# A change to a kernel

A Trainium2 kernel in Tile. Each change is traced through the code before it is run; then its result is given, and at the end why.

## The inputs

From the reference program:

~~~python
D_MODEL = 1024
BATCH = 1
SEQ = 256
DEPTH = 2
D_MIX = D_MODEL
D_POOL = D_MIX // 2
D_HGRN = D_MIX - D_POOL
POOL_WINDOWS = (2, 4, 8, 16)
N_POOL_GROUPS = len(POOL_WINDOWS)
POOL_GROUP_DIM = D_POOL // N_POOL_GROUPS
HGRN_HEADS = 4
HGRN_HEAD_DIM = D_HGRN // HGRN_HEADS
CHUNK = 64
D_IN = D_POOL + 4 * D_HGRN
D_FF = ((8 * D_MODEL // 3 + 127) // 128) * 128
ALPHA = (2.0 * DEPTH) ** 0.25
BETA = (8.0 * DEPTH) ** -0.25
LN_EPS = 1e-5
RMS_EPS = 1e-6
kernel_name = "macaron_pool_hgrn2_deepnorm_hybrid"
_drawn_inputs = setup_inputs
def setup_inputs(seed: int = 0) -> dict:
    key = jax.random.key(seed)
    ks = jax.random.split(key, 16)
    nrm = jax.random.normal
    f32 = jnp.float32
    x = nrm(ks[0], (BATCH, SEQ, D_MODEL), f32)
    w_in = nrm(ks[1], (DEPTH, D_MODEL, D_IN), f32) * D_MODEL ** -0.5
    pool_w = nrm(ks[2], (DEPTH, N_POOL_GROUPS, POOL_GROUP_DIM, POOL_GROUP_DIM), f32) * POOL_GROUP_DIM ** -0.5
    pool_scale = 1.0 + 0.02 * nrm(ks[3], (DEPTH, D_POOL), f32)
    lb_param = 0.5 * nrm(ks[4], (DEPTH, D_HGRN), f32)
    hgrn_norm_g = 1.0 + 0.02 * nrm(ks[5], (DEPTH, HGRN_HEAD_DIM), f32)
    w_out = nrm(ks[6], (DEPTH, D_MIX, D_MODEL), f32) * (D_MIX ** -0.5 * BETA)
    ffn1_gate = nrm(ks[7], (DEPTH, D_MODEL, D_FF), f32) * D_MODEL ** -0.5
    ffn1_up = nrm(ks[8], (DEPTH, D_MODEL, D_FF), f32) * D_MODEL ** -0.5
    ffn1_down = nrm(ks[9], (DEPTH, D_FF, D_MODEL), f32) * (D_FF ** -0.5 * BETA)
    ffn2_gate = nrm(ks[10], (DEPTH, D_MODEL, D_FF), f32) * D_MODEL ** -0.5
    ffn2_up = nrm(ks[11], (DEPTH, D_MODEL, D_FF), f32) * D_MODEL ** -0.5
    ffn2_down = nrm(ks[12], (DEPTH, D_FF, D_MODEL), f32) * (D_FF ** -0.5 * BETA)
    ln_g = 1.0 + 0.02 * nrm(ks[13], (DEPTH, 3, D_MODEL), f32)
    ln_b = 0.02 * nrm(ks[14], (DEPTH, 3, D_MODEL), f32)
    return {"x": x, "w_in": w_in, "pool_w": pool_w, "pool_scale": pool_scale, "lb_param": lb_param,
            "hgrn_norm_g": hgrn_norm_g, "w_out": w_out, "ffn1_gate": ffn1_gate, "ffn1_up": ffn1_up,
            "ffn1_down": ffn1_down, "ffn2_gate": ffn2_gate, "ffn2_up": ffn2_up, "ffn2_down": ffn2_down,
            "ln_g": ln_g, "ln_b": ln_b}
def setup_inputs(seed=0):
    import zlib
    import numpy as np
    out = dict(_drawn_inputs(seed))
    spreads = {}
    factors = {'pool_scale': 8.0, 'hgrn_norm_g': 8.0}
    for name, (base, spread) in spreads.items():
        noise = np.random.default_rng([zlib.crc32(name.encode()), seed]).standard_normal(out[name].shape)
        drawn = base * np.exp(spread * noise) if base else spread * noise
        out[name] = __import__('jax').numpy.asarray(drawn.astype(out[name].dtype))
    for name, factor in factors.items():
        out[name] = (out[name] * factor).astype(out[name].dtype)
    return out
~~~

## The kernel

This version passes the check below.

~~~python
from contextlib import ExitStack
import numpy as np
import concourse.bass as bass
import concourse.tile as tile
from concourse import mybir
from concourse.masks import make_identity
from concourse._compat import with_exitstack
F32 = mybir.dt.float32
F32R = mybir.dt.float32r
U8 = mybir.dt.uint8
AF = mybir.ActivationFunctionType
ALU = mybir.AluOpType
PSUM = bass.MemoryType.PSUM
P = 128
D = 1024
S = 256
DEPTH = 2
KT = D // P
DFF = 2816
GW = 256
NG = DFF // GW
NB = 5
NH = 4
ET = 1024
ALPHA = (2.0 * DEPTH) ** 0.25
LN_EPS = 1e-5
RMS_EPS = 1e-6
LEVELS = (128, 64, 32, 16, 8, 4, 2)
WINDOWS = (2, 4, 8, 16)
WOUT_ORDER = (4, 5, 6, 7, 0, 1, 2, 3)
TINY = 2.0 ** -60
NEG = -1e30
RAW, NW, NX, ND = 5, 8, 2, 6
BEHIND = 400
PINNED = 4
class Later:
    def __init__(self):
        self.clock, self.count, self.queue = 0, 0, []
    def __call__(self, slots, fn):
        self.queue.append((self.clock + slots, self.count, fn))
        self.count += 1
    def run(self, until):
        while self.queue:
            item = min(self.queue, key=lambda q: q[:2])
            if item[0] > until:
                return
            self.queue.remove(item)
            item[2]()
    def tick(self):
        self.clock += 1
        self.run(self.clock)
    def wait(self, ready):
        while not ready():
            item = min(self.queue, key=lambda q: q[:2])
            self.queue.remove(item)
            item[2]()
@with_exitstack
def trunk(ctx: ExitStack, tc: tile.TileContext, t, out: bass.AP):
    nc = tc.nc
    pool = lambda name, bufs, **kw: ctx.enter_context(tc.tile_pool(name=name, bufs=bufs, **kw))
    cp = pool("const", 1)
    rawp = pool("raw", RAW)
    wp = pool("w", NW)
    xp = pool("x", 3)
    xtp = pool("xt", 3)
    sp = pool("small", 2)
    gbp = pool("gb", 1)
    psa = pool("psa", 4, space=PSUM)
    psg = pool("psg", 2, space=PSUM)
    pst = pool("pst", 2, space=PSUM)
    ctx.enter_context(tc.manual_schedule(engines={mybir.EngineType.PE}))
    later = Later()
    def scoped(name):
        p = tc.tile_pool(name=name, bufs=1, side="right", reuse_waits="tile")
        return p, p.__enter__()
    def mm3(ps, lh, ll, wh, wl, start, stop):
        nc.tensor.matmul(ps, lh, wh, start=start, stop=False)
        nc.tensor.matmul(ps, lh, wl, start=False, stop=False)
        nc.tensor.matmul(ps, ll, wh, start=False, stop=stop)
        later.tick()
    def halves(dst_h, dst_l, src):
        nc.scalar.copy(dst_h, src)
        return nc.vector.tensor_tensor(dst_l, src, dst_h.bitcast(F32), ALU.subtract)
    pinned = [0]
    class Weight:
        def __init__(self, src, ring, bufs, cuts=1):
            self.src, self.ring, self.bufs, self.cuts = src, ring, bufs, cuts
            self.uses = 2
            self.parts = None
            stream.append(self)
        def load(self):
            p = wp if self.ring == "w" else scope[0]
            older = rings.setdefault(self.ring, []) if p else None
            if p is None or len(older) >= self.bufs and older[-self.bufs].uses:
                return False
            older.append(self)
            raw = rawp.tile([P, ET], F32, name="raw")
            wh = p.tile([P, ET], F32R, name=self.ring + "h", bufs=self.bufs)
            wl = p.tile([P, ET], F32R, name=self.ring + "l", bufs=self.bufs)
            for c in range(self.cuts):
                cs = slice(c * ET // self.cuts, (c + 1) * ET // self.cuts)
                nc.sync.dma_start(raw[:, cs], self.src[:, cs])
                ins = halves(wh[:, cs], wl[:, cs], raw[:, cs])
                if pinned[0]:
                    tc.keep_in_program_order(ins)
            pinned[0] = max(0, pinned[0] - 1)
            self.parts = (wh, wl)
            return True
        def used(self):
            self.uses -= 1
            if not self.uses:
                advance()
    stream, rings, scope, position = [], {}, [None], [0]
    def advance():
        with tc.high_priority(offset=-BEHIND):
            while position[0] < len(stream) and stream[position[0]].load():
                position[0] += 1
    def open_ffn():
        guard, scope[0] = scoped("ffn")
        advance()
        return guard
    def close_ffn(guard):
        scope[0] = None
        for ring in ("x", "d"):
            rings.pop(ring, None)
        guard.__exit__(None, None, None)
    x, xT = [None, None], [None, None]
    class Transposed:
        def __init__(self, nat, slots):
            self.h = xtp.tile([P, KT, P], F32R, name="xth")
            self.l = xtp.tile([P, KT, P], F32R, name="xtl")
            self.nat, self.done = nat, 0
            for n in slots:
                later(n, self.part)
        def part(self):
            c = self.done
            pt = pst.tile([P, 4, P], F32, name="pt")
            for k in range(4):
                nc.tensor.transpose(pt[:, k, :], self.nat[:, (4 * c + k) * P:(4 * c + k + 1) * P], ident)
            halves(self.h[:, 4 * c:4 * c + 4, :], self.l[:, 4 * c:4 * c + 4, :], pt)
            self.done = c + 1
    def project(hf, ps, ws):
        xt = xT[hf]
        for kt in range(KT):
            later.wait(lambda: xt.done > kt // 4)
            wh, wl = ws[kt // 2].parts
            cs = slice((kt % 2) * 512, (kt % 2) * 512 + 512)
            mm3(ps, xt.h[:, kt, :], xt.l[:, kt, :], wh[:, cs], wl[:, cs], kt == 0, kt == KT - 1)
            if kt % 2:
                ws[kt // 2].used()
    def load_x(hf):
        x[hf] = xp.tile([P, D], F32, name="x")
        for c in range(2):
            cs = slice(c * 512, c * 512 + 512)
            nc.sync.dma_start(x[hf][:, cs], t["x"][hf * P:(hf + 1) * P, cs])
    nc.scalar.preload_act_table_set("silu_and_others")
    load_x(0)
    ident = cp.tile([P, P], F32, name="ident")
    make_identity(nc, ident)
    neghalf = cp.tile([P, NH], F32, name="neghalf")
    nc.gpsimd.memset(neghalf, -0.5)
    cumM = cp.tile([P, 9, P], F32R, name="cumM")
    masks = cp.tile([P, 896], U8, name="masks")
    dmask = cp.tile([P, 512], U8, name="dmask")
    bands = cp.tile([P, 3, 4, P], F32, name="bands")
    pscale = cp.tile([P, DEPTH, 4], F32, name="pscale")
    la = cp.tile([P, 512], F32, name="la")
    lm = cp.tile([P, 512], F32, name="lm")
    def load_consts():
        for j in range(2):
            n = 4 + j
            cm = rawp.tile([P, n, P], F32, name="raw", padded_shape=[P, 5, P])
            nc.sync.dma_start(cm, t["cumM"][:, 4 * j:4 * j + n, :])
            nc.scalar.copy(cumM[:, 4 * j:4 * j + n, :], cm)
        for dst, src, n in ((masks, t["masks"], 896), (dmask, t["dmask"], 512)):
            st = rawp.tile([P, n], F32, name="raw")
            nc.sync.dma_start(st, src)
            nc.vector.tensor_copy(dst, st)
        nc.sync.dma_start(bands, t["bands"])
        nc.sync.dma_start(pscale, t["pscale"])
    def load_gb(l, i):
        g = gbp.tile([P, D], F32, name="lng")
        b = gbp.tile([P, D], F32, name="lnb")
        nc.sync.dma_start(g, t["ln_g"][l, i:i + 1, :].to_broadcast([P, D]))
        nc.sync.dma_start(b, t["ln_b"][l, i:i + 1, :].to_broadcast([P, D]))
        return g, b
    def layer_norm(hf, accs, scale, gb, slots, last=False):
        z = xp.tile([P, D], F32, name="x")
        st = sp.tile([P, 2, 6], F32, name="st")
        mv = sp.tile([P, 2], F32, name="mv")
        rs = sp.tile([P, 1], F32, name="rs")
        for c in range(2):
            cs = slice(c * 512, c * 512 + 512)
            nc.vector.scalar_tensor_tensor(z[:, cs], accs[c], scale, x[hf][:, cs], ALU.mult, ALU.add)
            nc.vector.bn_stats(st[:, c, :], z[:, cs])
        nc.vector.bn_aggr(mv, st.rearrange("p a b -> p (a b)"))
        nc.vector.tensor_scalar_add(rs, mv[:, 1:2], LN_EPS / ALPHA ** 2)
        nc.gpsimd.tensor_tensor(rs, rs, neghalf[:, 0:1], ALU.pow)
        for c in range(2):
            cs = slice(c * 512, c * 512 + 512)
            nc.vector.scalar_tensor_tensor(z[:, cs], z[:, cs], mv[:, 0:1], gb[0][:, cs], ALU.subtract, ALU.mult)
            nc.vector.scalar_tensor_tensor(z[:, cs], z[:, cs], rs, gb[1][:, cs], ALU.mult, ALU.add)
            if last:
                nc.sync.dma_start(out[hf * P:(hf + 1) * P, cs], z[:, cs])
        x[hf] = z
        pinned[0] = PINNED
        if not last:
            xT[hf] = Transposed(z, slots)
    class FFN:
        def __init__(self, l, w, ln_i, first=False, last=False):
            gu, dn = t["gu"][l, w], t["dn"][l, w]
            self.first, self.last = first, last
            self.slots = ((17, 19), (16, 18) if w else (13, 14))
            self.accs = [None, None]
            self.gw, self.dw, self.ht = {}, {}, {}
            self.ln = (l, ln_i)
            self.gb = None
            for g in range(NG):
                self.gw[g] = []
                for kq in range(4):
                    extra = (4 * g + kq) % (NW + NX) >= NW
                    self.gw[g].append(Weight(gu[g, kq], *(("x", NX) if extra else ("w", NW)),
                                             2 if first and g == 0 else 1))
                for n in {0: [] if not first else [0], 1: [1] if first else [0, 1]}.get(g, [g]):
                    self.dw[n] = [Weight(dn[2 * n + i], "d", ND) for i in range(2)]
        def G(self, g, hf):
            ps = psg.tile([P, 2 * GW], F32, name="gu")
            project(hf, ps, self.gw[g])
            sil = scope[0].tile([P, GW], F32, name="sil", bufs=2)
            hn = scope[0].tile([P, GW], F32, name="hn", bufs=2)
            nc.scalar.activation(sil, ps[:, 0:GW], AF.Silu)
            nc.vector.tensor_tensor(hn, sil, ps[:, GW:2 * GW], ALU.mult)
            later(6, lambda: self.T(g, hf, hn))
        def T(self, g, hf, hn):
            pt = pst.tile([P, 2, P], F32, name="pt")
            for i in range(2):
                nc.tensor.transpose(pt[:, i, :], hn[:, i * P:(i + 1) * P], ident)
            hth = scope[0].tile([P, 2, P], F32R, name="hth", bufs=3)
            htl = scope[0].tile([P, 2, P], F32R, name="htl", bufs=3)
            halves(hth, htl, pt)
            self.ht[g, hf] = (hth, htl)
        def D(self, g, hf):
            later.wait(lambda: (g, hf) in self.ht)
            hth, htl = self.ht[g, hf]
            if g == 0:
                self.accs[hf] = [psa.tile([P, 512], F32, name="acc") for _ in range(2)]
            if g == 4 and hf == 0:
                self.gb = load_gb(*self.ln)
                if self.first:
                    load_consts()
            dw = [w.parts for w in self.dw[g]]
            for c in range(2):
                cs = slice(c * 512, c * 512 + 512)
                for i in range(2):
                    mm3(self.accs[hf][c], hth[:, i, :], htl[:, i, :], dw[i][0][:, cs], dw[i][1][:, cs],
                        g == 0 and i == 0, g == NG - 1 and i == 1)
            for w in self.dw[g]:
                w.used()
            if g == NG - 1:
                layer_norm(hf, self.accs[hf], 0.5 / ALPHA, self.gb, self.slots[hf], self.last)
        def run(self):
            G, D = self.G, self.D
            G(0, 0)
            if self.first:
                G(0, 1)
                D(0, 0)
                G(1, 0)
                D(0, 1)
                G(2, 0)
                D(1, 0)
            else:
                G(1, 0)
                D(0, 0)
                G(0, 1)
                D(1, 0)
                G(2, 0)
                D(0, 1)
            G(1, 1)
            D(2, 0)
            for s in range(3, NG - 1):
                G(s, 0)
                D(s - 2, 1)
                G(s - 1, 1)
                D(s, 0)
            G(NG - 1, 0)
            G(NG - 2, 1)
            D(NG - 1, 0)
            G(NG - 1, 1)
            for g in range(NG - 3, NG):
                D(g, 1)
    def lower_bounds():
        pr = rawp.tile([P, 2, 512], F32, name="raw")
        for i in range(2):
            nc.sync.dma_start(pr[:, i, :], t["lb"][i:i + 1, :].to_broadcast([P, 512]))
        p0, p1 = pr[:, 0, :], pr[:, 1, :]
        m, r = la, lm
        nc.vector.tensor_tensor(m, p0, p1, ALU.max)
        for p in (p0, p1):
            nc.vector.tensor_tensor(p, p, m, ALU.subtract)
            nc.scalar.activation(p, p, AF.Exp)
        nc.vector.tensor_tensor(m, p0, p1, ALU.add)
        nc.vector.reciprocal(r, m)
        for p in (p0, p1):
            nc.vector.tensor_tensor(p, p, r, ALU.mult)
        nc.vector.tensor_tensor(p1, p0, p1, ALU.add)
        nc.vector.tensor_tensor(p1, p1, p0, ALU.subtract)
        nc.vector.tensor_scalar(p0, p1, -1.0, 1.0, ALU.mult, ALU.add)
        for dst, v in ((m, p1), (r, p0)):
            nc.vector.tensor_scalar_max(dst, v, TINY)
            nc.scalar.activation(dst, dst, AF.Ln)
            nc.vector.tensor_scalar(v, v, 0.0, NEG, ALU.is_le, ALU.mult)
            nc.vector.tensor_tensor(dst, dst, v, ALU.add)
    def log_sigmoid(dst, src, tmp):
        nc.scalar.activation(tmp, src, AF.Abs)
        nc.scalar.activation(tmp, tmp, AF.Exp, scale=-1.0)
        nc.scalar.activation(tmp, tmp, AF.Ln, bias=1.0)
        nc.vector.scalar_tensor_tensor(dst, src, 0.0, tmp, ALU.min, ALU.subtract)
    class Mixer:
        def __init__(self, l):
            self.l = l
            self.win = [[Weight(t["win"][l, b, kq], "w", NW) for kq in range(4)] for b in range(NB)]
            self.wout = {kt: Weight(t["wout"][l, kt], "w", NW) for kt in WOUT_ORDER}
        def run(self):
            mixer(self.l, self.win, self.wout)
    def mixer(l, win, wout):
        guard, mp = scoped("mix")
        def block(b, hf):
            ps = psg.tile([P, 512], F32, name="gu")
            project(hf, ps, win[b])
            return ps
        ps_f0 = block(0, 0)
        tc.keep_in_program_order(nc.scalar.preload_act_table_set("natural_log_exp_and_others"))
        pw = mp.tile([P, 4, P], F32, name="pw")
        nc.sync.dma_start(pw, t["pw"][l])
        gn = mp.tile([P, P], F32, name="gn")
        nc.sync.dma_start(gn, t["gn"][l:l + 1, :].to_broadcast([P, P]))
        lf, kn, qn, v, sg, u, mt = ([None, None] for _ in range(7))
        kT, qT, A256, Pm, P01 = [None, None], [None, None], [None, None], [None, None], [None]
        def mixed(hf):
            mt[hf] = (xtp.tile([P, KT, P], F32R, name="xth"), xtp.tile([P, KT, P], F32R, name="xtl"))
            return mt[hf]
        def post_f(hf, ps):
            f = mp.tile([P, 512], F32, name="tA", bufs=2)
            nc.scalar.copy(f, ps)
            tmp = mp.tile([P, 512], F32, name="tB", bufs=2)
            ls = mp.tile([P, 512], F32, name="tC", bufs=2)
            log_sigmoid(ls, f, tmp)
            if l > 0:
                nc.vector.tensor_tensor(ls, ls, lm, ALU.add)
            kn[hf] = mp.tile([P, 512], F32, name="kn")
            nc.vector.tensor_tensor(f, ls, f, ALU.subtract)
            nc.scalar.activation(kn[hf], f, AF.Exp)
            if l > 0:
                nc.vector.tensor_tensor(tmp, ls, la, ALU.subtract)
                nc.vector.tensor_tensor(ls, ls, la, ALU.max)
                nc.scalar.activation(tmp, tmp, AF.Abs)
                nc.scalar.activation(tmp, tmp, AF.Exp, scale=-1.0)
                nc.scalar.activation(tmp, tmp, AF.Ln, bias=1.0)
                nc.vector.tensor_tensor(ls, ls, tmp, ALU.add)
            lh = mp.tile([P, 512], F32R, name="lh", bufs=2)
            ll = mp.tile([P, 512], F32R, name="ll", bufs=2)
            halves(lh, ll, ls)
            lf[hf] = (lh, ll)
            def go():
                kT[hf] = flip(kn[hf], "kT")
            later(13, go)
        def flip(nat, name):
            pt = pst.tile([P, NH, P], F32, name="pt")
            for h in range(NH):
                nc.tensor.transpose(pt[:, h, :], nat[:, h * P:(h + 1) * P], ident)
            o = mp.tile([P, NH, P], F32, name=name, bufs=2)
            nc.vector.tensor_copy(o, pt)
            return o
        def post_q(hf, ps):
            A256[hf] = mp.tile([P, NH, P], F32, name=f"A{hf}")
            q = mp.tile([P, 512], F32, name="tA", bufs=2)
            nc.scalar.activation(q, ps, AF.Copy, scale=float(P) ** -0.5)
            def go():
                qT[hf] = flip(q, "qT")
                later(5, lambda: diagonal(hf))
                lag = 3 + 6 * l
                for h in range(NH):
                    later(lag + 2 * h, lambda h=h: decays(hf, h))
                later(lag + 8, lambda: grams(hf, 0))
                later(lag + 13, lambda: grams(hf, 1))
                if hf == 1:
                    later(lag + 17, cross)
            later(4, go)
        def diagonal(hf):
            Pm[hf] = mp.tile([P, NH, P], F32, name="Pm", bufs=2)
            nc.gpsimd.memset(Pm[hf], 0.0)
            pd = psa.tile([P, NH, P], F32, name="acc")
            for h in range(NH):
                nc.tensor.matmul(pd[:, h, :], kT[hf][:, h, :], qT[hf][:, h, :], start=True, stop=True)
            nc.vector.copy_predicated(Pm[hf], dmask.rearrange("p (h t) -> p h t", h=NH), pd)
        Es = [[None, None], [None, None]]
        def order(hf):
            return ([0, 1, 2, 3, 5, 6, 7], 4) if hf == 0 else ([0, 1, 2, 3, 4, 5, 6], 7)
        def decays(hf, h):
            lh, ll = lf[hf]
            hp, j = h // 2, h % 2
            if j == 0:
                Es[hf][hp] = mp.tile([P, 2, 8, P], F32, name="E", bufs=2)
            E = Es[hf][hp]
            hs = slice(h * P, (h + 1) * P)
            for c in range(2):
                pe = psa.tile([P, 4, P], F32, name="acc")
                m0 = 4 * c + c * hf
                nc.tensor.matmul(pe, lh[:, hs], cumM[:, m0:m0 + 4, :], start=True, stop=False)
                nc.tensor.matmul(pe, ll[:, hs], cumM[:, m0:m0 + 4, :], start=False, stop=True)
                nc.scalar.activation(E[:, j, 4 * c:4 * c + 4, :], pe, AF.Exp)
            if j == 0:
                return
            pairs = slice(2 * hp, 2 * hp + 2)
            idx, x256 = order(hf)
            for i in range(7):
                B = LEVELS[i]
                half = B // 2
                view = lambda a: a.rearrange("p j (n b) -> p j n b", b=B)
                e = view(E[:, :, idx[i], :])
                for src, sl in ((kT, slice(0, half)), (qT, slice(half, B))):
                    s_ = view(src[hf][:, pairs, :])
                    nc.vector.tensor_tensor(e[:, :, :, sl], e[:, :, :, sl], s_[:, :, :, sl], ALU.mult)
            nc.vector.tensor_tensor(A256[hf][:, pairs, :], E[:, :, x256, :],
                                    (kT if hf == 0 else qT)[hf][:, pairs, :], ALU.mult)
        def grams(hf, hp):
            E = Es[hf][hp]
            pairs = slice(2 * hp, 2 * hp + 2)
            idx, x256 = order(hf)
            for n in range(0, 7, 4):
                ps = psa.tile([P, 4, 2, 64], F32, name="acc")
                levels = range(n, min(n + 4, 7))
                view = lambda a, B: a.rearrange("p j (n b) -> p j n b", b=B)
                for i in levels:
                    B = LEVELS[i]
                    e = view(E[:, :, idx[i], :], B)
                    for j in range(2):
                        nc.tensor.matmul(ps[:, i - n, j, :], E[:, j, idx[i], :], e[:, j, :, B // 2:B],
                                         start=True, stop=True)
                for i in levels:
                    B = LEVELS[i]
                    nc.vector.copy_predicated(
                        view(Pm[hf][:, pairs, :], B)[:, :, :, B // 2:B],
                        masks[:, i * P:(i + 1) * P].rearrange("p (j n b) -> p j n b", j=2, b=B // 2),
                        ps[:, i - n].rearrange("p j (n b) -> p j n b", b=B // 2))
        def cross():
            px = psa.tile([P, NH, P], F32, name="acc")
            for h in range(NH):
                nc.tensor.matmul(px[:, h, :], A256[0][:, h, :], A256[1][:, h, :], start=True, stop=True)
            P01[0] = mp.tile([P, NH, P], F32, name="P01")
            nc.scalar.copy(P01[0], px)
        def post_v(hf, ps):
            v[hf] = mp.tile([P, 512], F32, name="v", bufs=2)
            nc.scalar.copy(v[hf], ps)
        def post_g(hf, ps):
            g = mp.tile([P, 512], F32, name="tA", bufs=2)
            nc.scalar.copy(g, ps)
            tmp = mp.tile([P, 512], F32, name="tB", bufs=2)
            s_ = mp.tile([P, 512], F32, name="sg", bufs=2)
            log_sigmoid(s_, g, tmp)
            nc.scalar.activation(s_, s_, AF.Exp)
            nc.vector.tensor_tensor(s_, s_, g, ALU.mult)
            for h in range(NH):
                nc.gpsimd.tensor_tensor(s_[:, h * P:(h + 1) * P], s_[:, h * P:(h + 1) * P], gn, ALU.mult)
            sg[hf] = s_
            later(7, lambda: output(hf))
        def output(hf):
            po = psa.tile([P, NH, P], F32, name="acc")
            for h in range(NH):
                hs = slice(h * P, (h + 1) * P)
                nc.tensor.matmul(po[:, h, :], Pm[hf][:, h, :], v[hf][:, hs], start=True, stop=hf == 0)
                if hf == 1:
                    nc.tensor.matmul(po[:, h, :], P01[0][:, h, :], v[0][:, hs], start=False, stop=True)
            sq = mp.tile([P, NH, P], F32, name="tB", bufs=2)
            nc.scalar.activation(sq, po, AF.Square)
            ms = sp.tile([P, NH], F32, name="ms")
            nc.vector.tensor_reduce(ms, sq, mybir.AxisListType.X, ALU.add)
            nc.vector.tensor_scalar(ms, ms, 1.0 / P, RMS_EPS, ALU.mult, ALU.add)
            nc.gpsimd.tensor_tensor(ms, ms, neghalf, ALU.pow)
            y = mp.tile([P, NH, P], F32, name="y", bufs=2)
            for h in range(NH):
                nc.vector.scalar_tensor_tensor(y[:, h, :], po[:, h, :], ms[:, h:h + 1],
                                               sg[hf][:, h * P:(h + 1) * P], ALU.mult, ALU.mult)
            def go():
                mixed(hf)
                pt = pst.tile([P, NH, P], F32, name="pt")
                for h in range(NH):
                    nc.tensor.transpose(pt[:, h, :], y[:, h, :], ident)
                halves(mt[hf][0][:, 4:8, :], mt[hf][1][:, 4:8, :], pt)
                ready[hf].add(1)
            later(9, go)
        ready = [set(), set()]
        def post_u(hf, ps):
            u[hf] = mp.tile([P, 512], F32, name="u", bufs=2)
            nc.scalar.copy(u[hf], ps)
            def pooled():
                pp = pst.tile([P, 4, P], F32, name="pt")
                for g in range(4):
                    gs = slice(g * P, (g + 1) * P)
                    if hf == 0:
                        nc.tensor.matmul(pp[:, g, :], u[0][:, gs], bands[:, 0, g, :], start=True, stop=True)
                    else:
                        nc.tensor.matmul(pp[:, g, :], u[1][:, gs], bands[:, 1, g, :], start=True, stop=False)
                        nc.tensor.matmul(pp[:, g, :], u[0][:, gs], bands[:, 2, g, :], start=False, stop=True)
                pl = mp.tile([P, 4, P], F32, name="tB", bufs=2)
                nc.scalar.copy(pl, pp)
                later(5, lambda: mapped(pl))
            def mapped(pl):
                py = pst.tile([P, 4, P], F32, name="pt")
                for g in range(4):
                    nc.tensor.matmul(py[:, g, :], pw[:, g, :], pl[:, g, :], start=True, stop=True)
                yt = mp.tile([P, 4, P], F32, name="tC", bufs=2)
                for g in range(4):
                    nc.vector.tensor_scalar_mul(yt[:, g, :], py[:, g, :], pscale[:, l, g:g + 1])
                halves(mt[hf][0][:, 0:4, :], mt[hf][1][:, 0:4, :], yt)
                ready[hf].add(0)
            later(5, pooled)
        post_f(0, ps_f0)
        post_q(0, block(1, 0))
        post_f(1, block(0, 1))
        post_q(1, block(1, 1))
        for b, post in ((2, post_v), (3, post_g), (4, post_u)):
            for hf in range(2):
                post(hf, block(b, hf))
        if l == 0:
            lower_bounds()
        gb = load_gb(l, 1)
        for hf in range(2):
            accs = [psa.tile([P, 512], F32, name="acc") for _ in range(2)]
            for n, kt in enumerate(WOUT_ORDER):
                later.wait(lambda: kt // 4 in ready[hf])
                wh, wl = wout[kt].parts
                for c in range(2):
                    cs = slice(c * 512, c * 512 + 512)
                    mm3(accs[c], mt[hf][0][:, kt, :], mt[hf][1][:, kt, :], wh[:, cs], wl[:, cs],
                        n == 0, n == KT - 1)
                wout[kt].used()
            layer_norm(hf, accs, 1.0 / ALPHA, gb, (16, 18) if hf else (13, 15))
        guard.__exit__(None, None, None)
    phases = []
    for l in range(DEPTH):
        phases += [FFN(l, 0, 0, first=l == 0), Mixer(l), FFN(l, 1, 2, last=l == DEPTH - 1)]
    with tc.manual_schedule(engines={mybir.EngineType.Activation, mybir.EngineType.DVE}):
        xT[0] = Transposed(x[0], (0, 0))
        later.run(0)
        guard, scope[0] = scoped("ffn")
        for w in phases[0].gw[0]:
            w.load()
    position[0] = 4
    load_x(1)
    xT[1] = Transposed(x[1], (5, 7))
    advance()
    for n, phase in enumerate(phases):
        if isinstance(phase, Mixer):
            close_ffn(guard)
            phase.run()
            guard = open_ffn()
        else:
            phase.run()
    close_ffn(guard)
def _constants():
    i = np.arange(P)
    s, tt = i[:, None], i[None, :]
    cum = np.zeros((P, 9, P), np.float32)
    masks = np.zeros((P, 7, 2, 64), np.float32)
    mats = []
    for n, B in enumerate(LEVELS):
        mid = (tt // B) * B + B // 2
        second = tt >= mid
        mats.append(np.where(second, (s >= mid) & (s <= tt), (s > tt) & (s < mid)))
        ok = (s // B == tt // B) & (s % B < B // 2) & (tt % B >= B // 2)
        cols = i[(i % B) >= B // 2]
        masks[:, n, :, :] = ok[:, None, cols]
    after, upto = s > tt, s <= tt
    for n, m in enumerate(mats[:4] + [after] + mats[4:] + [upto]):
        cum[:, n] = m
    dmask = np.broadcast_to(np.eye(P, dtype=np.float32)[:, None, :], (P, 4, P)).reshape(P, 512)
    bands = np.zeros((P, 3, 4, P), np.float32)
    for g, w in enumerate(WINDOWS):
        near = (s <= tt) & (tt - s < w)
        eye = (s == tt).astype(np.float32)
        bands[:, 0, g] = near / np.minimum(tt + 1, w).astype(np.float32) - eye
        bands[:, 1, g] = near / np.float32(w) - eye
        bands[:, 2, g] = (tt + P - s < w) / np.float32(w)
    return cum, masks.reshape(P, 896), dmask, bands
def _layout(inputs):
    a = {k: np.asarray(v) for k, v in inputs.items()}
    def gu(gate, up):
        both = np.stack([gate, up], axis=2).reshape(DEPTH, KT // 2, 2, P, 2, NG, GW)
        return both.transpose(0, 5, 1, 3, 2, 4, 6).reshape(DEPTH, NG, KT // 2, P, ET)
    w_in = a["w_in"].reshape(DEPTH, KT // 2, 2, P, NB, 512)[:, :, :, :, [2, 1, 3, 4, 0]]
    cum, masks, dmask, bands = _constants()
    return {
        "x": a["x"].reshape(S, D),
        "gu": np.stack([gu(a["ffn1_gate"], a["ffn1_up"]), gu(a["ffn2_gate"], a["ffn2_up"])], axis=1),
        "dn": np.stack([a["ffn1_down"], a["ffn2_down"]], axis=1).reshape(DEPTH, 2, DFF // P, P, D),
        "win": w_in.transpose(0, 4, 1, 3, 2, 5).reshape(DEPTH, NB, KT // 2, P, ET),
        "wout": a["w_out"].reshape(DEPTH, KT, P, D),
        "pw": a["pool_w"].transpose(0, 2, 1, 3),
        "pscale": a["pool_scale"].reshape(DEPTH, 4, P).transpose(2, 0, 1),
        "lb": a["lb_param"],
        "gn": a["hgrn_norm_g"],
        "ln_g": a["ln_g"],
        "ln_b": a["ln_b"],
        "cumM": cum,
        "masks": masks,
        "dmask": dmask,
        "bands": bands,
    }
def kernel(**inputs):
    import concourse.bacc as bacc
    from concourse.bass_utils import run_bass_kernel_spmd
    nc = bacc.Bacc("TRN2", target_bir_lowering=False, num_devices=1, dynamic_dma_scratch_size=1024)
    arrays, aps = {}, {}
    for name, v in _layout(inputs).items():
        v = np.ascontiguousarray(v)
        arrays[f"in_{name}"] = v
        aps[name] = nc.dram_tensor(f"in_{name}", v.shape, mybir.dt.from_np(v.dtype), kind="ExternalInput").ap()
    out = nc.dram_tensor("out_0", (S, D), F32, kind="ExternalOutput").ap()
    with tile.TileContext(nc) as tc:
        trunk(tc, aps, out)
    r = run_bass_kernel_spmd(nc, [arrays], core_ids=[0])
    return np.asarray(r.results[0]["out_0"]).reshape(1, S, D)
~~~

## The check

Each version is built for the chip and then run in the instruction-level simulator with its race detector on. The run must end, and the outputs must be finite and agree with the reference within bounds. A version can fail by a data race, a semaphore race, a deadlock, NaN or inf, wrong values, a read of memory that it has not written, or a refusal by the build. The simulator fills memory that was never written with NaN and refuses most reads of bytes that still belong to an earlier tile. Tile gives a tile its slot at its first write; tiles of one tag take their slots in the order in which the code first writes them, while other ready work may be reordered; a deadlock over slots is found when the kernel is built.

## Change 1, to the kernel above

~~~diff
--- before.py
+++ after.py
@@ -31,7 +31,7 @@
 TINY = 2.0 ** -60
 NEG = -1e30
 RAW, NW, NX, ND = 5, 8, 2, 6
-BEHIND = 400
+AHEAD, BEHIND = 100, 400
 PINNED = 4
 class Later:
     def __init__(self):
@@ -228,16 +228,18 @@
             project(hf, ps, self.gw[g])
             sil = scope[0].tile([P, GW], F32, name="sil", bufs=2)
             hn = scope[0].tile([P, GW], F32, name="hn", bufs=2)
-            nc.scalar.activation(sil, ps[:, 0:GW], AF.Silu)
-            nc.vector.tensor_tensor(hn, sil, ps[:, GW:2 * GW], ALU.mult)
-            later(6, lambda: self.T(g, hf, hn))
+            with tc.high_priority(offset=AHEAD):
+                nc.scalar.activation(sil, ps[:, 0:GW], AF.Silu)
+                nc.vector.tensor_tensor(hn, sil, ps[:, GW:2 * GW], ALU.mult)
+            later(4 if (g, hf) == (NG - 1, 1) else 6, lambda: self.T(g, hf, hn))
         def T(self, g, hf, hn):
             pt = pst.tile([P, 2, P], F32, name="pt")
             for i in range(2):
                 nc.tensor.transpose(pt[:, i, :], hn[:, i * P:(i + 1) * P], ident)
             hth = scope[0].tile([P, 2, P], F32R, name="hth", bufs=3)
             htl = scope[0].tile([P, 2, P], F32R, name="htl", bufs=3)
-            halves(hth, htl, pt)
+            with tc.high_priority(offset=AHEAD):
+                halves(hth, htl, pt)
             self.ht[g, hf] = (hth, htl)
         def D(self, g, hf):
             later.wait(lambda: (g, hf) in self.ht)
@@ -288,8 +290,8 @@
             G(NG - 1, 1)
             for g in range(NG - 3, NG):
                 D(g, 1)
-    def lower_bounds():
-        pr = rawp.tile([P, 2, 512], F32, name="raw")
+    def lower_bounds(mp):
+        pr = mp.tile([P, 2, 512], F32, name="E", bufs=2)
         for i in range(2):
             nc.sync.dma_start(pr[:, i, :], t["lb"][i:i + 1, :].to_broadcast([P, 512]))
         p0, p1 = pr[:, 0, :], pr[:, 1, :]
@@ -299,7 +301,9 @@
             nc.vector.tensor_tensor(p, p, m, ALU.subtract)
             nc.scalar.activation(p, p, AF.Exp)
         nc.vector.tensor_tensor(m, p0, p1, ALU.add)
-        nc.vector.reciprocal(r, m)
+        for c in range(4):
+            cs = slice(c * P, (c + 1) * P)
+            nc.vector.reciprocal(r[:, cs], m[:, cs])
         for p in (p0, p1):
             nc.vector.tensor_tensor(p, p, r, ALU.mult)
         nc.vector.tensor_tensor(p1, p0, p1, ALU.add)
@@ -522,8 +526,9 @@
         for b, post in ((2, post_v), (3, post_g), (4, post_u)):
             for hf in range(2):
                 post(hf, block(b, hf))
-        if l == 0:
-            lower_bounds()
+            if b == 3 and l == 0:
+                with tc.high_priority(offset=-BEHIND):
+                    lower_bounds(mp)
         gb = load_gb(l, 1)
         for hf in range(2):
             accs = [psa.tile([P, 512], F32, name="acc") for _ in range(2)]
~~~

### Trace

1. Hunks in order.
 - `AHEAD, BEHIND = 100, 400` adds one constant.
 - `G` wraps the Silu and the multiply in raised priority; they touch `sil`, `hn` and the `gu` PSUM tile. The delay of `T` becomes 4 for (10,1) only.
 - `T` raises the priority of `halves(hth, htl, pt)`.
 - `lower_bounds(mp)` takes `pr` from tag "E" of pool `mix` instead of `raw`.
 - `reciprocal` is cut into four column ranges.
 - The call moves from after the block loop to after b == 3, at lowered priority.

2. Names and shapes. `AHEAD` is module level and read inside `trunk`. `mp` is the mixer's pool, assigned by `scoped("mix")` before the loop. The only call passes it. `tc.high_priority(offset=...)` is already used with a negative offset; the positive one only changes scheduling order. `lower_bounds` stays a closure of `trunk`, so `la`, `lm` and `t` resolve.

3. Size of tag "E". `E` is [P,2,8,P] F32 = 2·8·128·4 = 8192 bytes per partition. `pr` is [P,2,512] F32 = 4096 bytes. Same-tag tiles share slots of the largest size and both requests say `bufs=2`, so the pool does not grow. In `raw` one request disappears; its other shapes are untouched.

4. Are all four `E` tiles of layer 0 written in code before `pr`? `post_q(1, ...)` queues `go` at +4. With l = 0, `lag` is 3, so `decays(1,h)` come at +7, +9, +11, +13, `grams(1,0)` at +15, `grams(1,1)` at +20 and `cross` at +24. Each `project` ticks 8 times. Blocks (2,0), (2,1), (3,0), (3,1) give 32 ticks, and 24 < 32. Every reader and writer of E is therefore emitted before `lower_bounds(mp)`. The sequence on the tag is E00, E01, E10, E11, `pr`.

5. Can the slot wait of `pr` deadlock? It needs an earlier E released; the last readers are `grams`' matmuls and the A256 multiply, all earlier in code. On PE, which keeps code order, those matmuls wait on `cumM`, `lf`, `kT`, `qT` and PSUM slots, none of which depends on `la`, `lm` or `pr`. No later E follows within this pool, and layer 1 opens a new `mix` pool. The wait points backwards only.

6. Is the overlay of `pr` over old E bytes ordered? The two `dma_start` calls into `pr[:, i, :]` write all 2·512 columns, and p0 and p1 are read only after. Tile derives the release of E and the wait of the DMA from recorded accesses, so no stale byte is read.

7. The pool closes at `guard.__exit__` while low-priority `lower_bounds` work may still be pending. The next "ffn" pool lies on the same side with `reuse_waits="tile"`, so the writes of those of its tiles that lie on the bytes of `pr` wait for the release of `pr`. That release needs only the two DMAs into `pr` and the ACT and DVE work on `pr`, `la`, `lm`, whose inputs are ready. The `pinned` halves are kept in program order; if one waits for `lower_bounds`, a later instruction waiting for an earlier one makes no cycle. Their slots are guarded by `older[-self.bufs].uses`, meaning all uses of the older weight were already emitted.

8. Who reads `la` and `lm`? `post_f` reads them only under `if l > 0`, in layer 1, later in code. Deferral by 400 cannot pass a true dependency, since Tile tracks RAW. `cumM` and the other constants are untouched.

9. Activation tables: deferred Exp and Ln may now fall between Silu calls of the next FFN. The Trainium skill's ScalarE page says a function missing from the active set gives a wrong result, but that a back-end pass puts a load before each activation that needs one. The kernel relies on that already: the third phase returns to Silu with no explicit preload. The price is switches, not values.

10. `reciprocal`: c = 0..3 gives columns 0:128, 128:256, 256:384, 384:512. Together these are all 512 of `r`, from `m` written just before. DVE-to-DVE dependencies get semaphores from Tile. The values are identical.

11. `T` at delay 4. The tail is G(10,0), G(9,1), D(10,0), G(10,1), D(8,1), D(9,1), D(10,1). D has 2·2 = 4 `mm3`, and `later.tick()` follows the three matmuls. T(10,1) thus fires after the last matmul of D(8,1). The `hth` order is T(9,0), T(8,1), T(10,0), T(9,1), T(10,1) on three slots. T(10,1) needs one slot back: that of T(10,0), whose readers, D(10,0)'s matmuls, already stand ahead on PE. D(8,1)'s matmuls stand ahead too at delay 4; at 3 not all of them would.

12. PSUM tag `pt`, two slots: the `layer_norm` of hf 0 queued `Transposed` at 13 and 14 after D(10,0). T(10,1) is now at 8+4 = 12, where it was 14 and tied behind part 1. The new order is T, part 0, part 1. T's `halves` needs only `hn` and the freed `hth` slot, so pt is evacuated without anything later on PE. Part 0 waits for `z` of half 0, which hangs on D(10,0), already ahead. `T` for 4 also needs `hn`, made from G(10,1), ahead on PE.

13. Raised priority of Silu, multiply and `halves`: could a tag's order be broken? First writes of one tag follow code order, and `sil`, `hn`, `hth` each have a single site. Operands and engines are unchanged, and a PSUM read still has its semaphore.

14. Forecast: nothing found breaks. The riskiest access is the DMA into `pr` over an E slot, closed by the tick count 24 < 32 and by no later `E` request in that pool. Next is the `hth` slot of T(10,1), closed by D(10,0)'s matmuls, the readers of T(10,0), standing ahead on PE. A pass is expected.

Verdict before the run: it passes the check (chance of passing: 88 in 100).

### Result

The version passed the check.

## Why change 1 passed

A near version was refused by the build:

~~~text
ValueError: Not enough space for pool "mix" with 78.5 kb per partition, max_allocated=0 in MemoryType.SB. There was 78.09375 kb per partition left
  Pool allocated at kernel.py:75
  line 626, in kernel: trunk(tc, aps, out)
~~~

From that version to this one:

~~~diff
--- before.py
+++ after.py
@@ -292,5 +292,5 @@
                 D(g, 1)
     def lower_bounds(mp):
-        pr = mp.tile([P, 2, 512], F32, name="lb")
+        pr = mp.tile([P, 2, 512], F32, name="E", bufs=2)
         for i in range(2):
             nc.sync.dma_start(pr[:, i, :], t["lb"][i:i + 1, :].to_broadcast([P, 512]))
@@ -527,5 +527,5 @@
             for hf in range(2):
                 post(hf, block(b, hf))
-            if b == 2 and l == 0:
+            if b == 3 and l == 0:
                 with tc.high_priority(offset=-BEHIND):
                     lower_bounds(mp)
~~~

The place closest to breaking is space in pool `mix`. Summed over its printed tags, the pool needs 74.5 KiB per partition, of which tag "E" takes 2 × 8192 = 16384 bytes. The line `pr = mp.tile([P, 2, 512], F32, name="E", bufs=2)` asks for 4096 bytes under that tag, whose slots are already larger, so the pool does not grow.

The near version wrote `name="lb"`, a new tag: 74.5 + 4 = 78.5 KiB. The message says "78.5 kb" against "78.09375 kb" left. This version leaves about 3.59 KiB free. The deciding rule, that tiles of one tag share slots sized to the largest, comes from the language; the limit comes from the message.

Sharing "E" is also safe in order. After `post_q(1, ...)`, the last `decays` runs at tick 13 and `grams(1,1)` at tick 20. The call after b == 3 comes at tick 32, with every "E" reader already emitted and no later "E" request in that pool. The near version's `b == 2` would put the call at tick 16, before `grams(1,1)`. What that does with tag "E" is not run, and the message concerns space alone.

On a chip. No chip run of this version is shown, and a pass in the simulator leaves that open.

The trace in hindsight. The forecast was right. Step 3 decided it (8192 against 4096 bytes, same tag), with steps 4 and 5 on order.

Step 12 is false. "queued `Transposed` at 13 and 14" is wrong: `self.slots` is a pair whose first entry is `(17, 19)`; the conditional covers only the second, so half 0 queues at 17 and 19. "it was 14 and tied behind part 1" is false too: the old 8 + 6 = 14 already came before 17. T, part 0, part 1 is the order before and after.

Step 7 rested partly on a guess about how pinned instructions order against `lower_bounds`; the run ended, which settles its deadlock doubt for the checker.

To carry over. When a temporary moves into another pool, add up that pool's tags and see whether the new request opens a tag or fits an existing slot; when it borrows a tag, count that the readers of enough earlier tiles to leave it a slot are emitted before it.
